# A change to a kernel

A Trainium2 kernel in Tile. Each change is traced through the code before it is run; then its result is given, and at the end why.

## The inputs

From the reference program:

~~~python
D_MODEL = 2048
BATCH = 1
SEQ = 256
DEPTH = 2
N_MEM = 256
N_MIXERS = 2
N_DIFF_LAYERS = (DEPTH + 1) // 2
N_MLA_LAYERS = DEPTH // 2
ROPE_THETA = 500000.0
Q_BLOCK = 128
EPS = 1e-6
DA_HEAD_DIM = 128
DA_HEADS = D_MODEL // (2 * DA_HEAD_DIM)
DA_ROT = DA_HEAD_DIM // 4
MLA_NOPE = 128
MLA_ROPE = 64
MLA_V = 128
MLA_HEADS = D_MODEL // MLA_V
MLA_Q_LORA = D_MODEL // 4
MLA_KV_LORA = D_MODEL // 4
CA_HEADS = 4
CA_HEAD_DIM = 128
D_FF = 4 * D_MODEL
kernel_name = "hybrid_diffattn_mla_memxattn_sqrelu"
_drawn_inputs = setup_inputs
def setup_inputs(seed: int = 0) -> dict:
    key = jax.random.key(seed)
    ks = jax.random.split(key, 22)
    D = D_MODEL
    return {
        "x": _normal(ks[0], (BATCH, SEQ, D), 1.0),
        "mem": _normal(ks[1], (BATCH, N_MEM, D), 1.0),
        "positions": jnp.broadcast_to(jnp.arange(SEQ, dtype=jnp.int32), (BATCH, SEQ)),
        "attn_norm": _gain(ks[2], (DEPTH, D)),
        "cross_norm": _gain(ks[3], (DEPTH, D)),
        "mlp_norm": _gain(ks[4], (DEPTH, D)),
        "mem_norm": _gain(ks[5], (D,)),
        "final_norm": _gain(ks[6], (D,)),
        "da_wqkv": _normal(ks[7], (N_DIFF_LAYERS, D, 3 * D), D ** -0.5),
        "da_lambda": _normal(ks[8], (N_DIFF_LAYERS, 4, DA_HEAD_DIM), 0.1),
        "da_subln": _gain(ks[9], (N_DIFF_LAYERS, 2 * DA_HEAD_DIM)),
        "da_wo": _normal(ks[10], (N_DIFF_LAYERS, D, D), D ** -0.5),
        "mla_wdown": _normal(ks[11], (N_MLA_LAYERS, D, MLA_Q_LORA + MLA_KV_LORA + MLA_ROPE), D ** -0.5),
        "mla_q_norm": _gain(ks[12], (N_MLA_LAYERS, MLA_Q_LORA)),
        "mla_kv_norm": _gain(ks[13], (N_MLA_LAYERS, MLA_KV_LORA)),
        "mla_wuq": _normal(ks[14], (N_MLA_LAYERS, MLA_Q_LORA, MLA_HEADS * (MLA_NOPE + MLA_ROPE)), MLA_Q_LORA ** -0.5),
        "mla_wukv": _normal(ks[15], (N_MLA_LAYERS, MLA_KV_LORA, MLA_HEADS * (MLA_NOPE + MLA_V)), MLA_KV_LORA ** -0.5),
        "mla_wo": _normal(ks[16], (N_MLA_LAYERS, MLA_HEADS * MLA_V, D), (MLA_HEADS * MLA_V) ** -0.5),
        "ca_wq": _normal(ks[17], (DEPTH, D, CA_HEADS * CA_HEAD_DIM), D ** -0.5),
        "ca_wkv": _normal(ks[18], (DEPTH, D, 2 * CA_HEADS * CA_HEAD_DIM), D ** -0.5),
        "ca_wo": _normal(ks[19], (DEPTH, CA_HEADS * CA_HEAD_DIM, D), (CA_HEADS * CA_HEAD_DIM) ** -0.5),
        "mlp_wup": _normal(ks[20], (DEPTH, D, D_FF), D ** -0.5),
        "mlp_wdown": _normal(ks[21], (DEPTH, D_FF, D), D_FF ** -0.5),
    }
def setup_inputs(seed=0):
    import zlib
    import numpy as np
    out = dict(_drawn_inputs(seed))
    spreads = {}
    factors = {'cross_norm': 8.0,
     'mlp_norm': 2.703,
     'mem_norm': 8.0,
     'final_norm': 2.789,
     'da_subln': 3.83,
     'mla_q_norm': 8.0,
     'mla_kv_norm': 8.0}
    for name, (base, spread) in spreads.items():
        noise = np.random.default_rng([zlib.crc32(name.encode()), seed]).standard_normal(out[name].shape)
        drawn = base * np.exp(spread * noise) if base else spread * noise
        out[name] = __import__('jax').numpy.asarray(drawn.astype(out[name].dtype))
    for name, factor in factors.items():
        out[name] = (out[name] * factor).astype(out[name].dtype)
    return out
~~~

## The kernel

This version passes the check below. Parts that the changes do not touch are left out, as marked.

~~~python
import math
from contextlib import ExitStack, nullcontext
import numpy as np
import concourse.bass as bass
import concourse.tile as tile
from concourse import mybir
from concourse._compat import with_exitstack
F32 = mybir.dt.float32
F32R = mybir.dt.float32r
I32 = mybir.dt.int32
U16 = mybir.dt.uint16
AF = mybir.ActivationFunctionType
ALU = mybir.AluOpType
AX = mybir.AxisListType
P = 128
D = 2048
S = 256
NT = 2
CH = 512
EPS = 1e-6
WARM = 9
RAWS = 7
MLP_BLOCKS = 8
LAST = MLP_BLOCKS - 1
SEVEN = (1, 2, 3, 4, 5, 6, 7)
SPREAD = {("p1", 1), ("p5", 1), ("p6", 0), ("p6", 1), ("p2", 0), ("p2", 1), ("p7", 1)}
EVS = 7
WEAVE = "A1", "A2", "A5", "A3", "A6 B1", "A7 B2", "A4", "B5", "B3", "B6", "B7", "B4"
# ... lines 29 to 35 stand in the diff
LAMBDA_INIT = 0.8 - 0.6 * math.exp(-0.3 * 0)
SC_DA = 1.0 / math.sqrt(128)
SC_MLA = 1.0 / math.sqrt(192)
SC_CA = 1.0 / math.sqrt(128)
DA_ROT, MLA_ROPE = 32, 64
NF = DA_ROT // 2 + MLA_ROPE // 2
G_ATTN, G_CROSS, G_MLP, G_MEM, G_Q, G_KV, G_SUB, NG = 0, 32, 64, 96, 112, 116, 120, 122
C_ID, C_MASK, C_FREQ, NC_ = 0, 128, 256, 256 + NF
@with_exitstack
def trunk(ctx, tc, x, xT, xT0, mem, memT, positions, gcols, gfinal, lam_vecs, consts, W, out):
    nc = tc.nc
    def pool(name, bufs, space=None):
        kw = {"space": space} if space else {}
        return ctx.enter_context(tc.tile_pool(name=name, bufs=bufs, **kw))
    keep = pool("keep", 1)
    wraw = pool("wraw", RAWS)
    whalf = pool("whalf", 4)
    units = pool("units", 12)
    work = pool("work", 2)
    small = pool("small", 3)
    banks = pool("banks", 8, bass.MemoryType.PSUM)
    turned = pool("turned", 6, bass.MemoryType.DRAM)
    serial = [0]
    def nm(s):
        serial[0] += 1
        return f"{s}_{serial[0]}"
    def unit():
        return units.tile([P, 2, 4, S], F32R, tag="unit", name=nm("unit"))
    def bank(tag="ax"):
        return banks.tile([P, CH], F32, tag="bank", name=nm(tag))
    clock = [0.0]
    side = []
    free_banks = [4]
    class Task:
        def __init__(self, gen):
            self.gen = gen
            self.done = False
            self.waits = None
            self.ready = clock[0]
            self.serial = serial[0]
            side.append(self)
            self.step()
        def step(self):
            try:
                d = next(self.gen)
            except StopIteration:
                self.done = True
                side.remove(self)
                return
            if isinstance(d, Task):
                self.waits = d
            else:
                self.waits = None
                self.ready = clock[0] + d
        def due(self):
            if self.waits is not None:
                if not self.waits.done:
                    return math.inf
                self.waits = None
                self.ready = clock[0]
            return self.ready
    def pump():
        while True:
            now = [t for t in side if t.due() <= clock[0]]
            if not now:
                return
            min(now, key=lambda t: (t.ready, t.serial)).step()
    def need(tasks):
        for task in tasks:
            while not task.done:
                nxt = min(side, key=lambda t: (t.due(), t.serial))
                clock[0] = max(clock[0], nxt.due())
                nxt.step()
    class Held:
        def __init__(self, tile=None):
            self.held = tile
            self.tasks = []
            self.part = None
        @property
        def tile(self):
# ... lines 116 to 374 left out
    def sum_squares(acc, src, scale=1.0):
        junk = work.tile([P, CH], mybir.dt.bfloat16, tag="junk", name=nm("junk"), bufs=1)
        return nc.scalar.activation(junk[:, : src.shape[1]], src, AF.Square, scale=scale, accum_out=acc)
    def rsqrt_mean(ss, n, count, extra=None):
        r = small.tile([P, 4], F32, tag="rs", name=nm("rs"))
        nc.vector.tensor_scalar(r[:, :n], ss, 1.0 / count, EPS, ALU.mult, ALU.add)
        nc.gpsimd.tensor_tensor(r[:, :n], r[:, :n], mhalf.broadcast_to([P, n]), ALU.pow)
        return r
    def row_norm(ss, count):
        tot = small.tile([P, 1], F32, tag="tot", name=nm("tot"))
        nc.vector.tensor_reduce(tot, ss, AX.X, ALU.add)
        return rsqrt_mean(tot, 1, count)
    def times(r, c, keep_name):
        o = small.tile([P, 1], F32, tag="times", name=nm(keep_name))
        nc.vector.tensor_scalar(o, r, c, None, ALU.mult)
        return o
    class Stream:
        def __init__(self, gcol, sent=None):
            self.gcol = gcol
            self.sent = sent
            self.units = {}
            self.ss = [small.tile([P, 4], F32, tag="ss", name=nm("ss"), bufs=6) for _ in range(NT)]
        def feed(self, c, t, ps):
            if c not in self.units:
                self.units[c] = Held(unit())
            xc = xs[t][:, c * CH : (c + 1) * CH]
            def task():
                sum_squares(self.ss[t][:, c : c + 1], xc)
                yield T_ADD
                pt = transpose4(xc, ps)
                split(self.units[c], t, scaled(pt, g[:, self.gcol + 4 * c : self.gcol + 4 * c + 4]))
                yield T_TURN
            def unscaled():
                if c in self.sent:
                    with urgent():
                        there = half_words(xc)
                    yield self.sent[c]
                    pt = turned_by_dma(there)
                    yield T_SENT + T_BACK - self.sent[c]
                else:
                    yield T_ADD
                    pt = transpose4(xc, ps)
                with behind(c == 2 and casts[-7]):
                    split(self.units[c], t, pt)
                sum_squares(self.ss[t][:, c : c + 1], xc)
                yield T_TURN
            self.units[c].run(task() if self.sent is None else unscaled())
        def norms(self):
            self.rstd = [row_norm(self.ss[t], D)[:, 0:1] for t in range(NT)]
        def scales(self, scale, tag):
            need([self.normed])
            return keep2(self.rstd, scale, tag)
        def done(self):
            def task():
                for c in range(4):
                    for i in self.units[c].tasks:
                        yield i
                self.norms()
                yield 0.0
            if self.sent is None:
                self.norms()
            else:
                self.normed = Task(task())
            return [self.units[c] for c in range(4)]
    class Forms(Stream):
        def __init__(self, gcol):
            super().__init__(gcol)
            self.turning = {}
            self.raw = [raw_tile().rearrange("p (k t) -> p k t", t=P) for _ in range(NT)]
            self.forms = {}
        def form(self, key):
            if key not in self.forms:
                self.forms[key] = Held(unit().rearrange("p a k (h t) -> p a (k h) t", t=P))
            return self.forms[key]
        def halves(self, key, x, src):
            f = self.form(key)
            hi = f[:, 0, 4 * x : 4 * x + 4]
            nc.scalar.copy(hi, src)
            nc.vector.tensor_tensor(f[:, 1, 4 * x : 4 * x + 4], src, f32(hi), ALU.subtract)
        def feed(self, c, t, ps):
            xc = xs[t][:, c * CH : (c + 1) * CH]
            def task():
# ... lines 457 to 467 stand in the diff
                rows = self.raw[t][:, 4 * c : 4 * c + 4]
                cols = g[:, self.gcol + 4 * c : self.gcol + 4 * c + 4]
                with urgent() if c in UP_SENT else nullcontext():
# ... lines 471 to 477 stand in the diff
            self.turning[t, c] = form.tasks[-1]
        def sum_of(self, key, inputs):
            for task in inputs:
                yield task
            for x in range(2):
                a11, a12, a21, a22 = (self.raw[t][:, 8 * h + 4 * x : 8 * h + 4 * x + 4] for t in range(NT) for h in range(2))
                o, p, q, op = {
                    "s1": (a22, a21, a22, ALU.subtract), "s2": (a22, a22, a11, ALU.subtract),
                    "s4": (a12, a12, a22, ALU.add), "s3": (a21, a11, a21, ALU.subtract),
                }[key]
                nc.vector.tensor_tensor(o, p, q, op)
                self.halves(key, x, o)
                yield T_SUM
        def done(self):
            self.rstd = [row_norm(self.ss[t], D)[:, 0:1] for t in range(NT)]
            inputs = [k for t in range(NT) for h in range(2) for k in self.forms[t, h].tasks]
            for key in ("s1", "s2", "s4", "s3"):
                task = Task(self.sum_of(key, inputs))
                self.form(key).tasks.append(task)
                inputs = [task]
            return self
        def unit_of(self, u):
            return FormUnit(self, u)
    class FormUnit:
        def __init__(self, forms, u):
            self.tiles = [forms.form((t, u // 2)) for t in range(NT)]
            self.at = 4 * (u % 2)
            self.tasks = [forms.turning[t, u] for t in range(NT)]
        def get(self, half, kk, t):
            return self.tiles[t][:, half, self.at + kk]
    summed = {}
    def add_residual(t, c, ps):
        xc = xs[t][:, c * CH : (c + 1) * CH]
        summed[c, t] = nc.vector.tensor_tensor(xc, xc, ps, ALU.add)
    def evacuate(ps, scale):
        e = work.tile([P, CH], F32, tag="ev", name=nm("ev"), bufs=EVS)
        nc.scalar.activation(e[:, : ps.shape[1]], ps, AF.Copy, scale=scale)
        return e
    def rope(view, cos, sin, heads, half):
        a, b = view[:, :, 0:half], view[:, :, half : 2 * half]
        c = cos.unsqueeze(1).broadcast_to([P, heads, half])
        s = sin.unsqueeze(1).broadcast_to([P, heads, half])
        m = [work.tile([P, heads, half], F32, tag=f"rope{i}", name=nm("rope"), padded_shape=[P, 4, 32], bufs=1) for i in range(2)]
        n = [work.tile([P, heads, half], F32, tag=f"rope{i + 2}", name=nm("rope"), padded_shape=[P, 4, 32], bufs=1) for i in range(2)]
        e = nc.gpsimd
        e.tensor_tensor(m[0], a, c, ALU.mult)
        e.tensor_tensor(m[1], b, s, ALU.mult)
        e.tensor_tensor(n[0], b, c, ALU.mult)
        e.tensor_tensor(n[1], a, s, ALU.mult)
        e.tensor_tensor(a, m[0], m[1], ALU.subtract)
        e.tensor_tensor(b, n[0], n[1], ALU.add)
    def heads_T(ps, t, scale, dst, rot=None, spare=False, given=None, by_dma=False):
        def task():
            while given and not given():
                yield 0.5
            e = evacuate(ps, scale() if given else scale)
            if rot:
                cos, sin, heads, half = rot
                rope(e.rearrange("p (h d) -> p h d", h=heads), cos, sin, heads, half)
            if by_dma:
                yield T_ROT + (14.0 if given else -3.0) if rot else 0.2
                there = half_words(e)
                yield T_SHORT
                landed = turned_by_dma(there)
                yield T_LAND
                split(dst, t, landed)
                yield T_TURN
                return
            yield T_ROT if rot else T_EV
            b = ps
            if spare:
                b = yield from side_bank()
            split(dst, t, transpose4(e, b))
            if spare:
                give_back()
            yield T_TURN
        dst.run(task())
    def values(ps, t, scale, dst):
        hi = dst[:, 0, 2 * t : 2 * t + 2, :].rearrange("p a b -> p (a b)")
        lo = dst[:, 1, 2 * t : 2 * t + 2, :].rearrange("p a b -> p (a b)")
# ... lines 558 to 682 left out
    def attend_diff(q, k, v, dst, coef, subcols, slack=0.0, sent=False):
# ... lines 684 to 694 left out
                    p0 = pr[:, 2 * i * nk : (2 * i + 1) * nk]
                    p1 = pr[:, (2 * i + 1) * nk : (2 * i + 2) * nk]
                    ai = a[:, i * nk : (i + 1) * nk]
                    nc.vector.tensor_scalar(ai, p1, rs[:, 2 * i + 1 : 2 * i + 2], None, ALU.mult)
                    nc.vector.scalar_tensor_tensor(ai, p0, rs[:, 2 * i : 2 * i + 1], ai, ALU.mult, ALU.add)
                planes = parted(a) if sent else None
            yield T_SM + 6.3 + slack
            if planes is not None:
                give_back()
                yield 2.0
                landed = turned_here(planes)
                yield T_JOIN
                pT = prob_T(joined(landed, planes), 2)
            else:
                pT = prob_T(a, 2, sb)
                give_back()
            yield T_TURN + 1.6
            if not out:
                out.append((yield from side_bank()))
            po = out[0]
            nb = nk // P
            for i, h in enumerate(heads):
                for kb in range(nb):
                    blk = slice((i * nb + kb) * P, (i * nb + kb + 1) * P)
                    mm3(
                        po[:, h * S : (h + 1) * S], pT[:, 0, blk], pT[:, 1, blk],
                        val(v, 0, kb, h * S, S), val(v, 1, kb, h * S, S), kb == 0, kb == nb - 1,
                    )
        def normed(t, blocks, out):
            for b in blocks:
                yield b
            po = out[0]
            ss = small.tile([P, 2], F32, tag="ss2", name=nm("ss2"))
            for h in range(2):
                sum_squares(ss[:, h : h + 1], po[:, h * S : (h + 1) * S])
            r = rsqrt_mean(ss, 2, S)
            os = work.tile([P, CH], F32, tag="ev", name=nm("os"), bufs=EVS)
            nc.vector.tensor_tensor(
                os.rearrange("p (h d) -> p h d", h=2), po.rearrange("p (h d) -> p h d", h=2),
                r[:, 0:2].unsqueeze(2).broadcast_to([P, 2, S]), ALU.mult,
            )
            if dst.part:
                yield T_NORM
                give_back()
                there = half_words(os)
                yield T_SHORT
                landed = turned_by_dma(there)
                yield T_LAND
                split(dst, t, scaled(landed, subcols, dst.part(t)))
                yield T_TURN
                return
            yield T_NORM + slack
            split(dst, t, scaled(transpose4(os, po), subcols))
            give_back()
            yield T_TURN
        def task():
            for i in q.tasks + k.tasks:
                yield i
            out = [[], []]
            b0 = Task(block(0, (0, 1), out[0]))
            yield 4.0
            b1 = Task(block(1, (0,), out[1]))
            n0 = Task(normed(0, [b0], out[0]))
            yield 4.0
            b2 = Task(block(1, (1,), out[1]))
            yield Task(normed(1, [b1, b2], out[1]))
            yield n0
        dst.run(task())
    def plan_k(name, n, width=CH, start=0):
        plan.extend((name, start + i, width) for i in range(n))
    def plan_rows(name, g):
        plan.extend((name, 4 * c + g, CH) for c in range(4))
    def plan_cross(l):
        plan.extend(lambda u=u: split_rows(W[f"ca_wq{l}"][u], G_CROSS + 16 * l + 4 * u) for u in range(4))
        plan_k(f"ca_wkv{l}", 4, start=4)
        plan_k(f"ca_wo{l}", 4)
    def plan_mlp(l):
        plan.extend(j for line in mlp_lines[l][:2] for item in line for j in item.jobs)
    class Chunk:
        def __init__(self, l, kind, halves, c=0, open=True, close=True):
# ... lines 775 to 781 stand in the diff
            return [Item(self, u, [job]) for u, job in enumerate(self.all)]
    class Item:
        def __init__(self, of, u, jobs):
            self.of, self.u, self.jobs = of, u, jobs
            self.early = None
    class Seven:
        kind = "seven"
        ORDER = "p1 p1 p5 p5 p6 p3 p6 p3 p2 p7 p2 p7 p4 p4".split()
        A = {"p1": (0, 0), "p2": (0, 1), "p3": "s4", "p4": (1, 1), "p5": "s1", "p6": "s2", "p7": "s3"}
        def __init__(self, l, b):
            self.l, self.b = l, b
            self.raw = {}
            self.banks = {}
        def fetch(self, i, j, x, onto=None, home=None):
            src = W[f"mlp_wup{self.l}"][4 * (2 * self.b + j) + 2 * i + x]
            if onto is not None:
                tc.keep_in_program_order(nc.gpsimd.dma_start(onto, src, accum_op=ALU.add))
                return onto
            raw = raw_tile() if home is None else home
            load(raw, src)
            return raw
        def job(self, p, x):
            def add(o, q):
                nc.vector.tensor_tensor(o, o, q, ALU.add)
            loads = {"p1": (("t", x), (0, 1)), "p6": ((22, x), (1, 1)), "p2": ((21, x), (1, 0))}
            def fetch():
                key, (i, j) = loads[p]
                if key not in self.raw:
                    home = f32(unit()).rearrange("p a k t -> p (a k t)") if p == "p1" and x == 0 and self.b < LAST - 2 else None
                    self.raw[key] = self.fetch(i, j, x, home=home)
            def run():
                r = self.raw
                if p in loads:
                    fetch()
                if p == "p1":
                    o = self.fetch(0, 0, x)
                    self.fetch(0, 0, x, r["t", x])
                elif p == "p5":
                    o = r["t", x]
                elif p == "p6":
                    o = r["t", x]
                    with behind(lows[-1]):
                        add(o, r[22, x])
                elif p == "p3":
                    o = r[22, x]
                    split = halves_of(o)
                    self.fetch(0, 1, x, o)
                    return split
                elif p == "p7":
                    o = r.pop((22, x))
                elif p == "p2":
                    o = r.pop((21, x))
                    with behind(lows[-1]):
                        add(r["t", x], o)
                else:
                    o = r.pop(("t", x))
                return halves_of(o)
            if p in loads:
                run.fetch = fetch
            return run
        def items(self):
            order = [(p, self.ORDER[:i].count(p)) for i, p in enumerate(self.ORDER)]
            return [Item(self, u, [self.job(*u)]) for u in order]
        def products(self, a, u, copied, out):
            p, x = u
            form = a.form(self.A[p])
            need(form.tasks)
            on = {"p6": "p1", "p7": "p1", "p4": "p1", "p3": "p5"}.get(p, p)
            if x == 0 and on == p:
                self.banks[p] = bank("pr")
            o = self.banks[on]
            for h, (hi, lo) in enumerate(take()):
                for k in range(2):
                    kk = 4 * x + 2 * h + k
                    wh, wl = (w[:, k * CH : (k + 1) * CH] for w in (hi, lo))
                    mmul(o, form[:, 0, kk], wh, kk == 0 and on == p, False, on != p)
                    mmul(o, form[:, 0, kk], wl, False, False, on != p)
                    mmul(o, form[:, 1, kk], wh, False, kk == 7, on != p)
                pump()
            if x == 0:
# ... lines 862 to 878 left out
    class Pair:
# ... lines 880 to 908 left out
        def job(self, p):
            def run():
# ... lines 911 to 913 left out
                assert all(i in self.steps for i in before)
# ... lines 915 to 945 left out
        def products(self, inputs, p, landed=None):
# ... lines 947 to 955 left out
            if p == "p4" and self.by_sides:
# ... lines 957 to 959 left out
                for side in range(2):
# ... lines 961 to 966 left out
                    xc = xs[row][:, col * CH + side * S : col * CH + (side + 1) * S]
                    with urgent():
                        added.append(nc.vector.tensor_tensor(xc, xc, o, op))
# ... lines 970 to 984 left out
            for t, j, op in self.ADDS[p]:
                c = self.cols[j]
                xc = xs[t][:, c * CH : (c + 1) * CH]
                with urgent(), behind(added and p == "p7" and added[-1]):
                    summed = nc.vector.tensor_tensor(xc, xc, o, op)
# ... lines 990 to 1162 left out
    def x_pieces(at, n):
        for t, c in [(t, c) for t in range(NT) for c in range(4)][at : at + n]:
            xc = xs[t][:, c * CH : (c + 1) * CH]
            load(xc, x[t * P : (t + 1) * P, c * CH : (c + 1) * CH])
            sum_squares(norm.ss[t][:, c : c + 1], xc)
    def first_norm():
        x_pieces(6, 2)
        norm.rstd = [row_norm(norm.ss[t], D)[:, 0:1] for t in range(NT)]
# ... lines 1171 to 1205 left out
    def mem_norm():
        for t in range(NT):
            ss = small.tile([P, 4], F32, tag="ss", name=nm("ss"), bufs=6)
            for c in range(4):
                mt = work.tile([P, CH], F32, tag="ev", name=nm("memrow"), padded_shape=[P, 4 * P], bufs=EVS)
                load(mt, mem[t * P : (t + 1) * P, c * CH : (c + 1) * CH])
                sum_squares(ss[:, c : c + 1], mt)
            r = row_norm(ss, D)
# ... lines 1214 to 1268 left out
                project_group(last, each=(lambda c: m.append(given_unit(memT, c, G_MEM))) if gi == 3 else None)
            if gi < 3:
                held = project(gi + 1)
            mid(gi)
            last = o
        mk = mem_keys(m)
        nxt = Stream(gcol, SENT)
        project_group(last, nxt)
        return nxt, m, mk
    def cross(l, norm, m, mk):
        a = norm.done()
        q = Held(unit())
        ps = matmul_chunk(a)
        rq = norm.scales(SC_CA, "rq")
        for t in range(NT):
            heads_T(ps[t], t, rq[t], q)
        o = Held(unit())
        mv = []
        attend4(
            lambda h, first: whole(q, mk, h, S), q.tasks + mk.tasks,
            lambda: mv[0] if mv else None, o, False,
        )
        mv.append(mem_values(m))
        return project_out([o], G_MLP + 16 * l)
    def mlp(l, norm, gnext):
        a = norm.done()
        rstd = keep2(norm.rstd, 1.0, "r1")
        hid = {}
        chunk = {}
        sums = {}
        copied = {}
        turning = {}
        def out(b, c, t, src, r, wait):
            if (b, c) not in hid:
                hid[b, c] = Held(unit())
            dst = hid[b, c]
            def task():
                nc.scalar.activation(r, src, AF.Relu, scale=rstd[t])
                nc.scalar.activation(r, r, AF.Square)
                if b < LAST and (b, c) != (0, 1):
                    mine = [half_words(r), None]
                    if b == 0:
                        yield T_STORE
                        mine[1] = turned_by_dma(mine[0])
                        yield T_LAND - 5.0
                        split_landed(dst, t, mine[1])
                        yield T_DMA
                        return
                    if (c, t) == (0, 1):
                        yield T_BATCH + (10.0 if b == LAST - 1 else 0.0)
                        for other in turning.pop(b):
                            other[1] = turned_by_dma(other[0])
                        yield T_STORE - T_BATCH
                        mine[1] = turned_by_dma(mine[0])
                    else:
                        turning.setdefault(b, []).append(mine)
                        while mine[1] is None:
                            yield 0.7
                    yield T_LAND
                    split_landed(dst, t, mine[1])
                    yield T_DMA
                    return
                yield wait
                pt = yield from side_bank()
                pt = transpose4(r, pt)
                if b < LAST or (t, c) != (1, 0):
                    split(dst, t, pt)
                if b == LAST:
                    pair.keep(t, c, pt)
                yield T_TURN
                give_back()
            dst.run(task())
        def finish_chunk(of, ps, landed):
            for t in range(NT):
                if of.kind == "up":
                    r = work.tile([P, CH], F32, tag="ev", name=nm("ev"), bufs=EVS)
                    out(*of.halves[0], t, ps[t], r, T_SQ)
                else:
                    add_residual(t, of.c, ps[t])
                    if landed:
# ... lines 1349 to 1355 stand in the diff
                of = item.of
                if item.early:
                    item.early(hid)
                if isinstance(of, Seven):
                    of.products(
                        a, item.u, copied,
                        lambda t, c, src, r, b=of.b: out(b, c, t, src, r, T_SQ + 7.0),
                    )
                    continue
                if isinstance(of, Pair):
                    of.products([hid[LAST, c] for c in range(2)], item.u, landed)
                    continue
                n = len(of.all)
                if item.u == 0:
                    if of.open:
                        sums[of.kind, of.c] = [bank("mm") for _ in range(NT)]
                    chunk["acts"] = acts_of(of)
                act = chunk["acts"][item.u]
                need(act.tasks)
                for h, (hi, lo) in enumerate(take()):
                    for t in range(NT):
                        unit_part(sums[of.kind, of.c][t], act, h, hi, lo, t, of.open and item.u == 0, of.close and item.u == n - 1)
                if item.u == n - 1 and of.close:
                    finish_chunk(of, sums.pop((of.kind, of.c)), landed)
        line, end, pair = mlp_lines[l]
        limit = free_banks[0] - 1
        free_banks[0] -= limit
        run(line)
        def last(nxt):
            left = {(c, t): 1 for c in range(4) for t in range(NT)}
            for item in end:
                if isinstance(item.of, Pair):
                    for t, j, _ in Pair.ADDS[item.u]:
                        left[item.of.cols[j], t] += 1
            def landed(c, t, ps, alone, side=None):
                if side == 0:
                    assert left[c, t] == 1
                    nxt(c, t, ps, side)
                    return
                left[c, t] -= 1
                if not left[c, t]:
                    assert alone
                    nxt(*((c, t, ps) if side is None else (c, t, ps, side)))
            run(end, landed)
            assert not any(left.values())
            free_banks[0] += limit
        if gnext is None:
            return last
        nxt = Stream(gnext)
        last(nxt.feed)
        return nxt
    da_scales = []
    hooks[1] = lambda: load(const, consts)
    hooks[2] = positions_and_lambda
    hooks[3] = lambda: x_pieces(1, 1)
    hooks[4] = lambda: x_pieces(2, 2)
    hooks[5] = lambda: (x_pieces(4, 2), tables())
    hooks[6] = first_norm
    hd = DA_ROT // 2
    def project_diff(gi):
        q, k = Held(), Held()
        for i, dst in enumerate((q, k)):
            ps = matmul_chunk(acts, by_k=gi == i == 0)
            for t in range(NT):
                heads_T(
                    ps[t], t, (lambda i=i, t=t: da_scales[i][t]) if gi == 0 else da_scales[i][t], dst, (cos[:, t, :hd], sin[:, t, :hd], 4, hd),
                    spare=gi == 3, given=(lambda: da_scales) if gi == 0 else None, by_dma=gi < 2 or (gi, i) == (2, 0),
                )
        ps = matmul_chunk(acts)
        v = unit()
        for t in range(NT):
            values(ps[t], t, da_scales[1][t], v)
        return q, k, v
    da_slacks = [0.0, 0.0, 2.0, 1.2]
    norm, m, mk = attention(
        project_diff,
        lambda h, o: attend_diff(*h, o, coef, gsub, da_slacks.pop(0), len(da_slacks) == 3),
        lambda gi: mem_norm() if gi == 1 else None,
        G_CROSS, da_pairs,
    )
# ... lines 1436 to 1448 left out
    def latent(es, gcol, sent=False):
# ... lines 1450 to 1466 left out
        for t in range(NT):
            ss = small.tile([P, 1], F32, tag="ssl", name=nm("ssl"))
            with urgent():
                sum_squares(ss, es[t])
                rs.append(rsqrt_mean(ss, 1, CH)[:, 0:1])
# ... lines 1472 to 1595 left out
    ss = [small.tile([P, 4], F32, tag="ss", name=nm("ss"), bufs=6) for _ in range(NT)]
# ... lines 1597 to 1609 left out
    def finish(c, t, ps, side=None):
# ... lines 1611 to 1613 left out
        if side == 0:
            assert n == 3
            with urgent():
                s = small.tile([P, 1], F32, tag="tot", name=nm("left"))
                sum_squares(s, xs[t][:, of], 1.0 / math.sqrt(D))
# ... lines 1619 to 1621 left out
        with urgent():
            squared = sum_squares(ss[t][:, n : n + 1], xs[t][:, of], 1.0 / math.sqrt(D))
            if n == 2:
                nc.vector.tensor_reduce(part[t], ss[t][:, :3], AX.X, ALU.add)
# ... lines 1626 to 1630 left out
        with urgent():
            r = small.tile([P, 1], F32, tag="times", name=nm("rf"))
            total = nc.vector.tensor_tensor(r, ss[t][:, 3:4], part[t], ALU.add)
# ... lines 1634 to 1656 left out
def _layout(i):
# ... lines 1658 to 1692 left out
    for l in range(2):
# ... lines 1694 to 1696 left out
        w[f"mlp_wup{l}"] = _pack(f["mlp_wup"][l])
# ... lines 1698 to 1717 left out
~~~

## The check

Each version is built for the chip and then run in the instruction-level simulator with its race detector on. The run must end, and the outputs must be finite and agree with the reference within bounds. A version can fail by a data race, a semaphore race, a deadlock, NaN or inf, wrong values, a read of memory that it has not written, or a refusal by the build. The simulator fills memory that was never written with NaN and refuses most reads of bytes that still belong to an earlier tile. Tile gives a tile its slot at its first write; tiles of one tag take their slots in the order in which the code first writes them, while other ready work may be reordered; a deadlock over slots is found when the kernel is built. The race detector takes semaphore waits and drains, with what follows from them, as order. Queue order serves between TensorE's matmuls and transposes, except in the row-tile case below; on another engine it does not order a compute instruction's write after an earlier compute instruction's read, whatever the distance. It also counts as data races, when nothing orders them, two engines on one PSUM bank and 32-partition quadrant, reads included; two matmuls from different row tiles of one tiling mode into one bank and quadrant; and two Pool instructions in which different Q7 cores both read or both write the same 16 partitions, the cores being counted from each operand's start partition. A wait on an engine's compute instruction covers its earlier compute instructions. Most reads of SBUF or PSUM bytes last written under another tensor's name are refused, padding included.

## Change 1, to the kernel above

~~~diff
--- before.py
+++ after.py
@@ -29,7 +29,8 @@
 CLOSING = "u A1 u A2 B1 u A5 B2 u B5 u A6 u A3 B6 u B3 u A7 A4 u B7 u B4"
 T_EV, T_TURN, T_ROT, T_SM, T_SQ, T_ADD, T_NORM, T_SUM, T_BATCH, T_STORE, T_LAND, T_DMA, T_SHORT = 2.6, 2.6, 12.0, 6.5, 4.4, 2.2, 7.2, 3.0, 17.0, 22.0, 7.0, 8.0, 11.0
 URGENT = 250
-UP_SENT = {0: ((1, 1), (2, 0))}
+UP_ORDER = 0, 2, 3, 1
+UP_SENT = {0: ((1, 1), (2, 0)), 1: ((3, 0), (3, 1))}
 SENT = {0: 7.0, 1: 7.0, 2: 4.0}
 T_PART, T_JOIN, T_SENT, T_BACK, T_HOME = 5.0, 4.6, 7.0, 5.0, 3.5
 NEG = -1.0e30
@@ -457,11 +458,13 @@
                 if c in UP_SENT:
                     with urgent():
                         there = half_words(xc)
+                    if c % 2:
+                        sum_squares(self.ss[t][:, c : c + 1], xc)
                     yield T_SENT
                     pt = turned_by_dma(there)
                     yield T_BACK
                 else:
-                    if c == 3:
+                    if c % 2:
                         sum_squares(self.ss[t][:, c : c + 1], xc)
                     yield T_ADD
                     pt = transpose4(xc, ps)
@@ -471,7 +474,7 @@
                     with behind(c in UP_SENT and summed[UP_SENT[c][t]]):
                         nc.vector.tensor_tensor(rows, pt, cols.unsqueeze(2).broadcast_to([P, 4, P]), ALU.mult)
                     self.halves((t, c // 2), c % 2, rows)
-                if c < 3:
+                if c % 2 == 0:
                     sum_squares(self.ss[t][:, c : c + 1], xc)
                 yield T_TURN
             form = self.form((t, c // 2)).run(task())
@@ -775,7 +778,7 @@
             self.kind, self.halves, self.c, self.open, self.close = kind, halves, c, open, close
             if kind == "up":
                 ((b, h),) = halves
-                self.all = [(f"mlp_wup{l}", 4 * (2 * b + h) + u, CH) for u in range(4)]
+                self.all = [(f"mlp_wup{l}", 4 * (2 * b + h) + u, CH) for u in UP_ORDER]
             else:
                 self.all = [(f"mlp_wdown{l}", 8 * b + 2 * c + h, CH) for b, h in halves]
         def items(self):
@@ -1349,7 +1352,7 @@
                         landed(of.c, t, ps[t], True)
         def acts_of(of):
             if of.kind == "up":
-                return [a.unit_of(u) for u in range(4)]
+                return [a.unit_of(u) for u in UP_ORDER]
             return [hid[k] for k in of.halves]
         def run(line, landed=None):
             for item in line:
~~~

### Trace

1. The hunks in order.
- Constants: `UP_ORDER = 0, 2, 3, 1` is new. `UP_SENT` gains key 1 with `((3, 0), (3, 1))`, so column chunk 1 of a `Forms` goes through the DRAM pool `turned` instead of a PE transpose in bank `ps`.
- `Forms.feed`, sent branch: odd c gets `sum_squares` before `yield T_SENT`. Unsent branch: `c == 3` becomes `c % 2`.
- `Forms.feed`, tail: `c < 3` becomes `c % 2 == 0`. This touches columns of `self.ss[t]`.
- `Chunk`: the "up" jobs list weight blocks in `UP_ORDER`.
- `acts_of`: activation units come in `UP_ORDER`.

2. Is each column of `ss[t]`, [P, 4], written exactly once?
- c=0 (sent, even): no early call; the tail `c % 2 == 0` writes column 0.
- c=1 (sent, odd): the early call writes column 1; the tail is skipped.
- c=2 (unsent, even): the tail only.
- c=3 (unsent, odd): the early call only.
All four columns are written once for each t, with unchanged operands, ACT reading `xs[t]` in SBUF.

3. Are the sums traced before their reader? `Forms.done` runs `row_norm(self.ss[t], D)` at once, without waiting for tasks, so a sum traced later would be missed. `Task.__init__` calls `self.step()`, so the code before the first yield is traced inside `feed`. Columns 1 and 3 are therefore always in place. With the tail placement, column 1 would have come 7.0 + 5.0 = 12 clock units after its feed, and the moved call avoids that. Column 0 keeps its delay of 12 from the first feed, and column 2 its 2.2. Neither the delay nor the matmul order of the output projection changes, so both are traced where they were relative to `done`. The clock increments are left out, but the diff does not touch them.

4. Can `summed[UP_SENT[c][t]]` miss a key? For c=1 it reads `summed[3, 0]` at t=0 and `summed[3, 1]` at t=1. `summed` is one dictionary for the whole kernel, filled by `add_residual`. If the lookup ran before chunk 3 of this projection, would it raise KeyError? The attention before `cross` ends in `project_group(last, nxt)`, whose residual adds cover every (c, t), since its `Stream` needs four units at both t. Its call to `add_residual` is in left-out lines. Within this projection, a chunk is one unit: 2 halves x 2 k x 3 products x 2 t = 24 matmuls, about 5 us by the warm gap of the Trainium skill's TensorE page. Chunk 3 closes about 10 units after chunk 1, and the lookup is at 12 units. The fresh entry is expected; an older entry would only be a weaker ordering hint.

5. Can `behind` close a cycle? The edge goes from an already traced vector add to a later traced multiply. `summed[3, t]` depends on chunk 3's matmuls and on the old `xs`. Chunk 1's form is not an input of them. Chunk 1's `ps` is not held by the sent branch either, because `transpose4(xc, ps)` is no longer called for c=1, so that bank frees sooner. Every edge points forward in trace order.

6. Data path for c=1. `half_words(xc)` reads `xs[t][:, 512:1024]` after the residual add that wrote it. `turned_by_dma(there)` returns the landed tile, and the multiply reads it against `cols` broadcast to [P, 4, P]. c=0 has the same shapes. `rows = self.raw[t][:, 4:8]` and `cols = g[:, gcol+4 : gcol+8]` are the right slices. The bodies of `half_words` and `turned_by_dma` are left out. Dependencies through tiles are Tile's, and it serializes transposing DMAs, which the DMA page warns must not overlap across streams.

7. `turned` (the DRAM pool). A `Forms` now sends 2 x 2 = 4 pieces; `Stream` with `SENT` of three keys sends 6 in the same kind of window. Each piece is stored at once and read 7 units later, so c=0's two are read around the time c=1's are stored or soon after. No holder waits on a later writer.

8. Slots of `wraw` (7). `raw[t]` is not given a slot by `raw_tile()` but at its first write. Previously c=1 reached its multiply at about 5 + 2.2 and could be first; now c=2 is first, just ahead of c=0, at about 13, so a few weight loads may precede the raw tiles. Does that deadlock? A cycle needs the seven preceding tiles to include one whose release is traced later than this write and depends on it. Loads ahead of the cast are bounded by the prefetch distance, which does not depend on this moment, and the output-projection casts do not need `raw`. The prefetch code is left out, so this remains the residual risk. Unit tiles: `form((t, 0))` is first written by c=0 and `form((t, 1))` by c=2; all four are needed together in either order, and 12 slots hold them.

9. Weight order. `Chunk.all` for block (b, h) gives indices 4(2b+h) + 0, 2, 3, 1. `acts_of` gives units 0, 2, 3, 1. At item.u = 0: weight 0 with unit 0, start flag set by `item.u == 0`. At item.u = 1: weight 2 with unit 2. At item.u = 3: weight 1 with unit 1, stop flag by `item.u == n - 1`. `item.u` is the enumerate position, so the flags stay first and last. `plan_mlp` uses `item.jobs`, the same list, so loads and `take()` agree. Contraction order alters only rounding. `Seven` forms its own index and form key and is untouched.

10. Does unit 1 wait for its form? `need(act.tasks)` uses `forms.turning[t, 1]` for both t, set in `feed` after `run`. `need` advances the clock until the task is done. The strided sums `sum_of` wait on all form tasks through `inputs`, chunk 1's included, before overwriting `raw` in place.

11. Neighbours on ACT. The early `sum_squares` writes the shared `junk` (bufs=1) and column 1 of `ss`; `half_words` only reads `xc`. Two reads do not conflict, and the later residual adds into `xs` are ordered by Tile's tracking.

12. Weighing. No printed line gives a fault: sums precede `row_norm`, weights and units are permuted together, the keys exist. The riskiest new access is the multiply reading chunk 1's landed tile into `raw[t]`, consumed at item.u = 3; `need(act.tasks)` and the tile dependency close it. What remains is a slot cycle in unseen pools. The forecast is a pass.

Verdict before the run: it passes the check (chance of passing: 86 in 100).

### Result

The version passed the check.

## Why change 1 passed

A near version read memory that it had not written, or went out of bounds:

~~~text
RuntimeError: Attempt to read data for sbuf tensor ss_901_4269 (id: 819) accessed memory that's potentially conflicting with
  - ss_4_113 (line 397, id: 19)
~~~

From that version to this one:

~~~diff
--- before.py
+++ after.py
@@ -459,9 +459,11 @@
                     with urgent():
                         there = half_words(xc)
+                    if c % 2:
+                        sum_squares(self.ss[t][:, c : c + 1], xc)
                     yield T_SENT
                     pt = turned_by_dma(there)
                     yield T_BACK
                 else:
-                    if c == 3:
+                    if c % 2:
                         sum_squares(self.ss[t][:, c : c + 1], xc)
                     yield T_ADD
@@ -473,5 +475,5 @@
                         nc.vector.tensor_tensor(rows, pt, cols.unsqueeze(2).broadcast_to([P, 4, P]), ALU.mult)
                     self.halves((t, c // 2), c % 2, rows)
-                if c < 3:
+                if c % 2 == 0:
                     sum_squares(self.ss[t][:, c : c + 1], xc)
                 yield T_TURN
~~~

The place most easily broken is column 1 of `self.ss[t]`. `Forms.done` builds `row_norm(self.ss[t], D)` at once and waits for no task, so every column must be written in the trace before it. Chunk 1 is now sent, and its task yields `T_SENT` and `T_BACK`, 12 clock units, before its tail. A sum left in the tail can come after `done`.

The near version had exactly that: `if c < 3` kept chunk 1's sum behind both yields. Its message refuses a read of `ss_901_4269` because the bytes conflict with `ss_4_113`, an earlier tile of the same tag. The likely reader is the `tensor_reduce` in `row_norm`, over a column that the new tile had not yet written; the message names no instruction.

Here the sent branch calls `sum_squares` under `if c % 2` before `yield T_SENT`. `Task.__init__` ends in `self.step()`, so that call is traced inside `feed`, and so before `done`. The unsent branch does the same for chunk 3, and the tail `if c % 2 == 0` keeps each column written once. Chunks 0 and 2 keep their former places.

The deciding rule, that a read of bytes still belonging to an earlier tile is refused, comes from the stated check and the message; the early first step comes from the code.

The trace in hindsight. The forecast was right. Step 3 decided it: it found that `done` waits for no task, that `self.step()` runs the first stretch inside `feed`, and that the moved call spares column 1 the 12 units. Step 2's count of one write per column holds. Steps 4, 6, 7 and 8 rested on left-out lines: the advance of the clock per chunk, `half_words` and `turned_by_dma`, the users of `turned`, and the prefetch of weights. Step 4's figure of about 5 us per chunk is an estimate. The pass settles, for the build and the simulator, the doubts about the `summed` key, the slots of `wraw`, and a cycle through `behind`; it settles nothing about the chip.

To carry over. When a task gains a delay before its tail, check every tile written in that tail against readers that are built without waiting for the task, and count that each column is still written once before them.
